# A change to a kernel

A Trainium2 kernel in raw Bass. Each change is traced through the code before it is run; then its result is given, and at the end why.

## The inputs

From the reference program:

~~~python
D_MODEL = 1024
BATCH = 1
SEQ = 256
DEPTH = 1
HEAD_DIM = 64
RMS_EPS = 1e-6
NEG_INF = -1e30
ATTN_SCALE = HEAD_DIM ** -0.5
POOL_WIDTH = 512
POOL_GROUPS = 4
POOL_GROUP_DIM = POOL_WIDTH // POOL_GROUPS
POOL_WINDOWS = (2, 4, 8, 16)
SWA_Q_HEADS = 8
SWA_KV_HEADS = 2
SWA_GROUP = SWA_Q_HEADS // SWA_KV_HEADS
SWA_WINDOW = 128
SWA_BLOCK = 128
SWA_WIDTH = SWA_Q_HEADS * HEAD_DIM
SWA_KV_WIDTH = SWA_KV_HEADS * HEAD_DIM
MOBA_HEADS = 8
MOBA_BLOCK = 256
MOBA_TOPK = 3
MOBA_Q_CHUNK = 64
MOBA_WIDTH = MOBA_HEADS * HEAD_DIM
N_BRANCH = 3
IN_SIZES = (POOL_WIDTH, POOL_WIDTH,
            SWA_WIDTH, SWA_KV_WIDTH, SWA_KV_WIDTH, SWA_WIDTH,
            MOBA_WIDTH, MOBA_WIDTH, MOBA_WIDTH, MOBA_WIDTH,
            N_BRANCH * D_MODEL)
IN_WIDTH = sum(IN_SIZES)
DEPTH_2 = 2
CHUNK = 64
LEFT_CHUNKS = 8
BAND_CHUNKS = LEFT_CHUNKS + 1
BAND = BAND_CHUNKS * CHUNK
MIX_WIDTH = D_MODEL
RWKV_WIDTH = MIX_WIDTH // 2
ATT_WIDTH = MIX_WIDTH - RWKV_WIDTH
DECAY_LORA = 64
def setup_inputs(seed=0):
    out = dict(first_inputs(seed))
    for name, value in second_inputs(seed + 1).items():
        if name != "x":
            out[name + "_2"] = value
    return out
def setup_inputs(seed=0):
    import zlib
    import numpy as np
    out = dict(_drawn_inputs(seed))
    spreads = {}
    factors = {'sink_logits': 8.0,
     'l0_a0_2': 3.565,
     'l0_k_k_2': 4.249,
     'l0_lnx_b_2': 6.618,
     'l1_pw1_b_2': 6.966,
     'l1_dw_b_2': 3.564,
     'l1_ln_b_2': 7.48,
     'l1_pw2_b_2': 4.721}
    for name, (base, spread) in spreads.items():
        noise = np.random.default_rng([zlib.crc32(name.encode()), seed]).standard_normal(out[name].shape)
        drawn = base * np.exp(spread * noise) if base else spread * noise
        out[name] = __import__('jax').numpy.asarray(drawn.astype(out[name].dtype))
    for name, factor in factors.items():
        out[name] = (out[name] * factor).astype(out[name].dtype)
    return out
~~~

## The kernel

This version passes the check below. Parts that the changes do not touch are left out, as marked.

~~~python
from contextlib import ExitStack
import math
import numpy as np
import concourse.bass as bass
from concourse import mybir
F32 = mybir.dt.float32
F32R = mybir.dt.float32r
ALU = mybir.AluOpType
ACT = mybir.ActivationFunctionType
AX_X = mybir.AxisListType.X
P = 128
T = 256
# ... lines 13 to 18 left out
UNIT = 2048
RAWS, WBUFS = 4, 3
# ... lines 21 to 33 left out
def shape_constants():
# ... lines 35 to 61 left out
    for w in POOL_WINDOWS:
        put(f"late{w}", ((i <= j) & (j < i + w)) / w - (i == j))
# ... lines 64 to 98 left out
def plan():
# ... lines 100 to 126 left out
    norm("n0")
# ... lines 128 to 234 left out
GAIN = {"n0": "norm_g", "n2": "l0_norm_mix_2", "f0": "l0_norm_ffn_2", "n4": "l1_norm_mix_2",
        "f1": "l1_norm_ffn_2"}
def build(nc, A, consts_d, ext_d, out_d):
# ... lines 238 to 249 left out
    with ctx:
# ... lines 251 to 253 left out
        def E(name):
            if name not in sems:
                sems[name] = ctx.enter_context(nc.semaphore(name))
            return sems[name]
        raw = sb("raw", [P, RAWS, UNIT])
        wh = sb("wh", [P, WBUFS, UNIT], F32R)
        wl = sb("wl", [P, WBUFS, UNIT], F32R)
# ... lines 261 to 317 left out
        late = pool_m[:, 1024:1536]
# ... lines 319 to 347 left out
        tset = [[half for pair in places for half in (pair[:, 0:512], pair[:, 512:1024])]
# ... lines 349 to 407 left out
        def _(sp):
# ... lines 409 to 411 left out
            for n in range(NU):
# ... lines 413 to 416 left out
                if n >= RAWS:
                    sp.wait_ge(E("lo_split"), n - RAWS + 1)
                sp.dma_start(raw[:, n % RAWS, :].rearrange("p (j n) -> p j n", n=cols),
# ... lines 420 to 427 left out
        def _(pool):
# ... lines 429 to 519 left out
            nc.gpsimd.tensor_tensor(acc[:, 2:4, :], acc[:, 2:4, :], rest2, ALU.subtract).then_inc(E("ln_pool_centred"), 1)
# ... lines 521 to 524 left out
        def _(act):
# ... lines 526 to 533 left out
            def split(u):
                if u >= NU:
                    return
                act.wait_ge(E(f"unit_loaded{u % RAWS}"), 16 * (u // RAWS + 1))
                if u >= WBUFS:
                    wait_unit_used(act, u - WBUFS)
                nc.scalar.activation(wh[:, u % WBUFS, :], raw[:, u % RAWS, :], ACT.Copy).then_inc(E("hi_split"), 1)
            def next_unit():
                split(unit[0] + 2)
                unit[0] += 1
            def copy_out(dst, name, cols=512, scale=1.0):
# ... lines 545 to 548 left out
                nc.scalar.activation(dst, src, ACT.Copy, scale=scale).then_inc(empty(name), 1)
            def squares(residual=None, gain=False, order=None):
                if order:
                    pass
                elif residual is None or residual.startswith("dn"):
                    order = [(0, 0), (0, 1), (1, 0), (1, 1)]
                else:
                    order = [(0, 0), (1, 0), (0, 1), (1, 1)]
                for t, c in order:
                    if residual is None:
                        act.wait_ge(E(f"x_loaded{t}"), 16)
                    else:
                        wait_empty(act, f"{residual}_{2 * t + c}" if residual.startswith("dn") else f"{residual}{c}_{t}")
                    nc.scalar.activation(scratch[:, t * DM + c * 512:t * DM + c * 512 + 512],
                                         xn[:, t, 512 * c:512 * c + 512], ACT.Square, scale=DM ** -0.5,
                                         accum_out=SS[:, 2 * t + c:2 * t + c + 1]).then_inc(E("squares_summed"), 1)
                    if gain:
                        act.wait_ge(E("gained"), 2 * c + t + 1)
                        h = slice(t * DM + c * 512, t * DM + c * 512 + 512)
                        nc.scalar.activation(slot(6, 2)[:, h], gained[:, h], ACT.Square, scale=DM ** -0.5,
                                             accum_out=SSG[:, 2 * t + c:2 * t + c + 1]).then_inc(E("squares_summed"), 1)
            def split_norm(tag, qs=range(4)):
                for q in qs:
                    wait_full(act, f"{tag}_t{q}")
                    for i in range(2):
                        k = 2 * q + i
                        nc.scalar.activation(xh[:, k, :], bank(f"{tag}_t{q}")[:, i * T:(i + 1) * T], ACT.Copy,
                                             scale=vcol(GAIN[tag], k)).then_inc(E("norm_hi"), 1)
            def silu_tanh(name, k):
                wait_empty(act, f"{name}_0"), wait_empty(act, f"{name}_1")
                if k >= 2:
                    act.wait_ge(E("silu_done"), k - 1)
                nc.scalar.activation(chunks(thb[:, k % 2, 0:512]), sz[k // 2][:, 2 * (k % 2):2 * (k % 2) + 2, :], ACT.Tanh,
                                     scale=0.5).then_inc(E("silu_tanh"), 1)
            def split_y(chunk, n, use):
                k = ysplit[0]
                ysplit[0] += 1
                wait_empty(act, use)
                nc.scalar.activation(yh[:, chunk:chunk + n, :], chunks(ytmp[:, k % 2, 0:n * T]), ACT.Copy)\
                    .then_inc(E("y_hi"), 1)
            def exps(a):
                act.wait_ge(E("neg_max"), a + 1)
                k = a % 8
                m = NMAX[:, 2 * k:2 * k + 2]
                for i, (lo, hi) in enumerate(((0, P), (P, 384))):
                    nc.scalar.activation(att[:, a % 2, lo:hi], att[:, a % 2, lo:hi], ACT.Exp, bias=m[:, i:i + 1],
                                         accum_out=DEN[:, 2 * k + i:2 * k + i + 1]).then_inc(E("exp_done"), 1)
                if a < 8:
                    nc.scalar.activation(ES[:, 2 * k:2 * k + 2], m, ACT.Exp, bias=sinkb[:, a:a + 1])\
                        .then_inc(E("exp_done"), 1)
            def heads_step(s, n):
                pair = s // 2
                if s % 2 == 0 and s:
                    for a in (2 * pair - 2, 2 * pair - 1):
                        wait_full(act, f"pt{a}")
                        if a >= 2:
                            wait_full(act, f"o{a // 2 - 1}")
                        nc.scalar.activation(ptb[:, a % 2, :], bank(f"pt{a}")[:, 0:384], ACT.Copy).then_inc(empty(f"pt{a}"), 1)
                if s % 2 and s < n:
                    exps(s)
                next_unit()
                if s % 2 == 0 and s < n:
                    exps(s)
                if s % 2 and s > 1:
                    split_y(3 + pair, 1, f"o{pair - 1}")
            def heads_moved(s, base, n):
                pair = (base + s) // 2
                if s % 2 == 0 and s:
                    for a in (2 * pair - 2, 2 * pair - 1):
                        wait_full(act, f"pt{a}")
                        wait_full(act, f"o{a // 2 - 1}")
                        nc.scalar.activation(ptb[:, a % 2, :], bank(f"pt{a}")[:, 0:384], ACT.Copy).then_inc(empty(f"pt{a}"), 1)
                elif s > 1:
                    wait_full(act, f"o{pair - 1}")
                    nc.scalar.activation(yh[:, 3 + pair - base // 2, :], bank(f"o{pair - 1}")[:, 0:T], ACT.Copy)\
                        .then_inc(E("o_hi"), 1)
            act.dma_start(vrows[0:8, :], vec("norm_g").rearrange("(k c) -> k c", c=P)).then_inc(E("norm_g_loaded"), 16)
# ... lines 626 to 632 stand in the diff
            next_unit()
            copy_out(ax[:, 0, :], "ax0")
            copy_out(ax[:, 1, :], "ax1")
            next_unit()
            silu_tanh("az0", 0)
            next_unit()
            wait_full(act, "vec1")
            mark(nc.scalar.activation(dwt[:, :], bank("vec1")[:, 0:TAP_GROUPS * 32], ACT.Copy))
            nc.scalar.activation(vt[:, 8:NVROWS], bank("vec1")[:, 256 + 8:256 + NVROWS], ACT.Copy)\
                .then_inc(empty("vec1"), 1)
            wait_empty(act, "vec1")
            a, b = VROW["pool_scale"], VROW["l0_w0_2"]
            mark(nc.scalar.activation(HSCALE, vt[:, a:a + 4], ACT.Copy, scale=0.5))
            mark(nc.scalar.activation(HW0, vt[:, b:b + 4], ACT.Copy, scale=0.5))
            mark(nc.scalar.activation(HA0, vt[:, b + 4:b + 8], ACT.Copy, scale=0.5))
            b = VROW["l1_pw1_b_2"]
            mark(nc.scalar.activation(hb, vt[:, b + 8:b + 16], ACT.Copy, scale=0.5))
            b = VROW["l1_ln_w_2"]
            mark(nc.scalar.activation(hln, vt[:, b:b + 16], ACT.Copy, scale=0.5))
            b = VROW["l0_shift_mu_2"]
            nc.scalar.activation(omu, vt[:, b:b + 14], ACT.Copy, scale=-1.0, bias=1.0).then_inc(E("vec_cols_ready"), 1)
            silu_tanh("az1", 1)
            for i in range(2):
                copy_out(pooled[:, 2 * i:2 * i + 2, :], f"pool{i}")
            for i in range(2):
                split_y(2 * i, 2, f"mix{i}")
            for i in range(2):
                next_unit()
            next_unit()
            wait_full(act, "bkv")
            for g in range(2):
                r = slice(g * HD, (g + 1) * HD)
                nc.scalar.activation(bk[r, g, :], bank("bkv")[r, 0:T], ACT.Copy).then_inc(E("keys_out"), 1)
            nc.scalar.activation(bvt, bank("bkv")[:, T:2 * T], ACT.Copy).then_inc(empty("bkv"), 1)
            act.wait_ge(E("keys_out"), 2)
            for g in range(2):
                act.dma_start(bk[(1 - g) * HD:(2 - g) * HD, g, :], bk[g * HD:(g + 1) * HD, g, :])\
                    .then_inc(E("keys_doubled"), 16)
            act.wait_ge(E("sinks_loaded"), 16)
            heads = iter(range(18))
            def step():
                s = next(heads, None)
                if s is None:
                    next_unit()
                else:
                    heads_step(s, 16)
            next_unit()
            for i in range(2):
                if i == 0:
                    copy_out(bv, "bv", 256)
                step()
                silu_tanh(f"bz{i}", 2 + i)
            for i in range(4):
                step()
            step()
            copy_out(cv[:, 0, :], "cv0")
            copy_out(cv[:, 1, :], "cv1")
            step()
            for i in range(2):
                step()
                silu_tanh(f"cz{i}", 4 + i)
            def merged_hi(first, end):
                for k in range(first, end):
                    act.wait_ge(E("merged"), k // 2 + 1)
                    nc.scalar.activation(xh[:, k, :], merged[:, k, :], ACT.Copy, scale=0.5).then_inc(E("merged_hi"), 1)
            for m in range(3):
                for i in range(4):
                    step()
                    wait_empty(act, f"g{m}_{i}_0"), wait_empty(act, f"g{m}_{i}_1")
                    nc.scalar.activation(gate[:, 2 * i:2 * i + 2, :], gate[:, 2 * i:2 * i + 2, :], ACT.Tanh, scale=0.5)\
                        .then_inc(E("gate_tanh"), 1)
                for i in range(2):
                    if m == 2 and i == 1:
                        merged_hi(0, 4)
# ... lines 707 to 710 left out
            split_norm("n2", (0, 1))
            next_unit()
            squares("wo", gain=True)
            split_norm("n2", (2, 3))
            act.wait_ge(E("shift_zeroed"), 4)
            for n, u in enumerate(RW_ORDER):
# ... lines 717 to 720 left out
                for j in range(2):
                    nc.scalar.activation(thb[:, n % 2, 257 * j + 1:257 * j + 257], scaled_rows[n % 2][:, j * T:(j + 1) * T],
                                         ACT.Copy, scale=vcol("l0_shift_mu_2", 2 * u + j)).then_inc(E("mu_part"), 1)
# ... lines 724 to 741 left out
                elif n == 2:
                    act.wait_ge(E("rows_mixed"), 3)
                    for c in range(4):
                        mark(nc.scalar.activation(chunks(kk)[:, c, :], kT[:, c, :], ACT.Copy, scale=vcol("l0_k_k_2", c)))
# ... lines 746 to 772 left out
            for pair in range(2):
                for i, (name, who) in enumerate(INVERSE):
                    for g in (2 * pair, 2 * pair + 1):
# ... lines 776 to 779 left out
                        if name == "AV":
                            wait_full(act, use)
                            tt, par = divmod(g, 2)
                            nc.scalar.activation(Z[:, 1, tt, par::2, :],
                                                 bank(use)[:, 0:256].rearrange("p (h d) -> p h d", h=4), ACT.Copy)\
# ... lines 785 to 796 left out
            def half(t):
                return slice(t * P, (t + 1) * P)
            def group_squares(t):
                wait_empty(act, f"gm{t}")
                nc.scalar.activation(ysq[:, :, half(t)], centred[:, :, half(t)], ACT.Square).then_inc(E("gn_squares"), 1)
            def group_deviation(t):
                wait_full(act, f"gv{t}")
                nc.scalar.activation(group_sd[:, half(t)], bank(f"gv{t}")[:, 0:P], ACT.Sqrt, scale=1.0 / HD, bias=EPSG)\
                    .then_inc(empty(f"gv{t}"), 1)
            copy_out(YT[:, :, half(0)], "y0")
            group_squares(0)
            copy_out(YT[:, :, half(1)], "y1")
            group_deviation(0)
            group_squares(1)
            def rwkv_high(t):
                act.wait_ge(E("rwkv_out"), t + 1)
                nc.scalar.activation(yh[:, 0:4, half(t)], centred[:, :, half(t)], ACT.Copy).then_inc(E("rwkv_hi"), 1)
# ... lines 814 to 818 left out
            def ffn(tag, k0, residual):
                split_norm(tag)
                squares(residual)
                for i in range(FF_STEPS + 1):
                    if i < FF_STEPS:
                        next_unit()
                        k = k0 + i
                        for t in range(2):
                            wait_full(act, f"up{tag}_{i}_{t}")
                            nc.scalar.activation(thb[:, k % 2, t * T:(t + 1) * T], bank(f"up{tag}_{i}_{t}")[:, T:2 * T], ACT.Copy)\
# ... lines 829 to 832 left out
                        nc.scalar.activation(yh[:, 2 * (i % 3):2 * (i % 3) + 2, :], chunks(ytmp[:, k % 2, :]), ACT.Copy)\
# ... lines 834 to 838 left out
            split_norm("n4", (0, 1))
            squares("dnf0", order=((0, 1), (1, 1)))
            split_norm("n4", (2, 3))
# ... lines 842 to 861 left out
            nc.scalar.activation(ln_shift, bank("lnc")[:, 0:T], ACT.Copy, scale=2.0 / DM).then_inc(empty("lnc"), 1)
# ... lines 863 to 877 left out
            nc.scalar.activation(ln_rest, bank("lnm")[:, 0:T], ACT.Copy, scale=1.0 / DM).then_inc(empty("lnm"), 1)
# ... lines 879 to 888 left out
            def ln_hi(n, first, count):
                act.wait_ge(E("ln_silu"), n + 1)
                nc.scalar.activation(xh[:, first:first + count, :], lnsq[:, first:first + count, :], ACT.Copy, scale=0.5)\
# ... lines 892 to 921 left out
            nc.scalar.activation(xn[:, 1, 512:DM], xn[:, 1, 512:DM], ACT.Copy, scale=RSTD[:, 1:2]).then_inc(E("end_scaled"), 1)
# ... lines 923 to 925 left out
        def _(dve):
# ... lines 927 to 935 left out
            def split(u):
                if u >= NU:
                    return
                dve.wait_ge(E("hi_split"), u + 1)
                if u >= WBUFS:
                    wait_unit_used(dve, u - WBUFS)
                nc.vector.tensor_tensor(wl[:, u % WBUFS, :], raw[:, u % RAWS, :], wh[:, u % WBUFS, :].bitcast(F32),
                                        ALU.subtract).then_inc(E("lo_split"), 1)
            def next_unit():
                split(unit[0] + 2)
                unit[0] += 1
            def next_unit_half(i):
                u, h = unit[0] + 2, slice(i * UNIT // 2, (i + 1) * UNIT // 2)
                if i == 0:
                    dve.wait_ge(E("hi_split"), u + 1)
                    wait_unit_used(dve, u - WBUFS)
                ins = nc.vector.tensor_tensor(wl[:, u % WBUFS, h], raw[:, u % RAWS, h], wh[:, u % WBUFS, h].bitcast(F32),
                                              ALU.subtract)
                if i:
                    ins.then_inc(E("lo_split"), 1)
# ... lines 956 to 989 left out
            def split_norm(tag, qs=range(4)):
                for q in qs:
                    xsplits[0] += 2
                    dve.wait_ge(E("norm_hi"), xsplits[0])
                    for i in range(2):
                        k = 2 * q + i
                        ins = nc.vector.scalar_tensor_tensor(
                            out=xl[:, k, :], in0=bank(f"{tag}_t{q}")[:, i * T:(i + 1) * T], scalar=vcol(GAIN[tag], k),
                            in1=xh[:, k, :].bitcast(F32), op0=ALU.mult, op1=ALU.subtract)
                        if i:
                            ins.then_inc(empty(f"{tag}_t{q}"), 1)
                        else:
                            mark(ins)
# ... lines 1003 to 1005 left out
                    nc.vector.reduce_sum(dst[:, t, :], bank(f"{name}_{t}").rearrange("p (w t) -> p t w", w=2), AX_X)\
                        .then_inc(empty(f"{name}_{t}"), 1)
            def sz_pair(k):
                return sz[k // 2][:, 2 * (k % 2):2 * (k % 2) + 2, :]
            def silu(k):
                dve.wait_ge(E("silu_tanh"), k + 1)
                nc.vector.scalar_tensor_tensor(out=sz_pair(k), in0=chunks(thb[:, k % 2, 0:512]), scalar=1.0, in1=sz_pair(k),
                                               op0=ALU.add, op1=ALU.mult).then_inc(E("silu_done"), 1)
            def split_y(chunk, n):
                k = ysplit[0]
                ysplit[0] += 1
                dve.wait_ge(E("y_hi"), k + 1)
                nc.vector.tensor_tensor(yl[:, chunk:chunk + n, :], chunks(ytmp[:, k % 2, 0:n * T]),
                                        yh[:, chunk:chunk + n, :].bitcast(F32), ALU.subtract).then_inc(E("y_lo"), 1)
            def scores(a):
                k = a % 8
                buf = att[:, a % 2, :]
                wait_full(dve, f"sc{a}")
                if a >= 2:
                    wait_full(dve, f"pt{a - 2}")
                src = bank(f"sc{a}")
                if a < 16:
                    mask = const("mask_swa" if a < 8 else "mask_causal")
                    nc.vector.scalar_tensor_tensor(out=buf, in0=src[:, 0:384], scalar=SCALE, in1=mask, op0=ALU.mult,
                                                   op1=ALU.add).then_inc(empty(f"sc{a}"), 1)
                else:
                    b = band[:, a - 16, :]
                    mark(nc.vector.scalar_tensor_tensor(out=buf[:, 0:P], in0=src[:, 0:P], scalar=SCALE,
                                                        in1=b[:, P - 1::-1], op0=ALU.mult, op1=ALU.add))
                    nc.vector.scalar_tensor_tensor(out=buf[:, P:384], in0=src[:, P:384], scalar=SCALE,
                                                   in1=b[:, T - 1::-1], op0=ALU.mult, op1=ALU.add)\
                        .then_inc(empty(f"sc{a}"), 1)
                wait_empty(dve, f"sc{a}")
                mark(nc.vector.reduce_max(ES[:, 2 * k:2 * k + 1], buf[:, 0:P], AX_X))
                mark(nc.vector.reduce_max(ES[:, 2 * k + 1:2 * k + 2], buf[:, P:384], AX_X))
                sync()
                if a < 8:
                    nc.vector.tensor_scalar(NMAX[:, 2 * k:2 * k + 2], ES[:, 2 * k:2 * k + 2], sinkb[:, a:a + 1], -1.0,
                                            ALU.max, ALU.mult).then_inc(E("neg_max"), 1)
                else:
                    nc.vector.tensor_scalar(NMAX[:, 2 * k:2 * k + 2], ES[:, 2 * k:2 * k + 2], -1.0, None, ALU.mult)\
                        .then_inc(E("neg_max"), 1)
            def probabilities(a):
                k = a % 8
                dve.wait_ge(E("exp_done"), exps_done(a))
                den = DEN[:, 2 * k:2 * k + 2]
                if a < 8:
                    mark(nc.vector.tensor_tensor(den, den, ES[:, 2 * k:2 * k + 2], ALU.add))
                    sync()
                mark(nc.vector.reciprocal(den, den))
                sync()
                for i, (lo, hi) in enumerate(((0, P), (P, 384))):
                    nc.vector.tensor_scalar(att[:, a % 2, lo:hi], att[:, a % 2, lo:hi], den[:, i:i + 1], None, ALU.mult)\
                        .then_inc(E("probs_ready"), 1)
            def heads_out(s, base):
                pair = (base + s) // 2 - 1
                if base == 0:
                    k = ysplit[0]
                    wait_full(dve, f"o{pair}")
                    nc.vector.scalar_tensor_tensor(out=ytmp[:, k % 2, 0:T], in0=bank(f"o{pair}")[:, 0:T], scalar=0.5,
                                                   in1=sz[1 + pair // 4][:, pair % 4, :], op0=ALU.mult, op1=ALU.mult)\
                        .then_inc(empty(f"o{pair}"), 1)
                    split_y(4 + pair, 1)
                else:
                    c = 4 + pair - base // 2
                    dve.wait_ge(E("o_hi"), pair - base // 2 + 1)
                    nc.vector.tensor_tensor(yl[:, c, :], bank(f"o{pair}")[:, 0:T], yh[:, c, :].bitcast(F32),
                                            ALU.subtract).then_inc(empty(f"o{pair}"), 1)
            def heads_step(s, base, n):
                if s % 2 == 0:
                    if s < n:
                        scores(base + s), scores(base + s + 1)
                elif s > 1:
                    heads_out(s, base)
            def heads_after(s, base, n):
# ... lines 1081 to 1089 stand in the diff
                next_unit()
                wide_sum(sz_pair(i), f"az{i}")
                silu(i)
            dve.wait_ge(E("vec_cols_ready"), 1)
            dve.wait_ge(E("consts_loaded"), 16)
            for i in range(2):
                wait_full(dve, f"mix{i}")
                for j in range(2):
                    g = 2 * i + j
                    ins = nc.vector.scalar_tensor_tensor(
                        out=ytmp[:, i, j * T:(j + 1) * T], in0=bank(f"mix{i}")[:, j * T:(j + 1) * T],
                        scalar=HSCALE[:, g:g + 1], in1=sz[0][:, g, :], op0=ALU.mult, op1=ALU.mult)
                    if j:
                        ins.then_inc(empty(f"mix{i}"), 1)
                    else:
                        mark(ins)
                split_y(2 * i, 2)
            for i in range(2):
                next_unit()
                wide_sum(bq[:, 2 * i:2 * i + 2, :], f"bq{i}")
            next_unit()
            head = [0]
            def step():
                if head[0] < 18:
                    heads_step(head[0], 0, 16)
            def after():
                next_unit()
                heads_after(head[0], 0, 16)
                head[0] += 1
            next_unit()
            for i in range(2):
                wide_sum(sz_pair(2 + i), f"bz{i}")
                step()
                after()
                if i:
                    silu(2)
            for name, dst in (("cq", cq), ("ck", ck)):
                for i in range(2):
                    wide_sum(dst[:, 2 * i:2 * i + 2, :], f"{name}{i}")
                    step()
                    after()
                    if (name, i) == ("cq", 0):
                        silu(3)
            for i in range(2):
                step()
                after()
            for i in range(2):
                wide_sum(sz_pair(4 + i), f"cz{i}")
                step()
                after()
                if i:
                    silu(4)
            def merged_lo(first, end):
                for k in range(first, end):
                    dve.wait_ge(E("merged_hi"), k + 1)
                    nc.vector.scalar_tensor_tensor(out=xl[:, k, :], in0=merged[:, k, :], scalar=0.5,
                                                   in1=xh[:, k, :].bitcast(F32), op0=ALU.mult, op1=ALU.subtract)\
                        .then_inc(E("merged_lo"), 1)
            for m in range(3):
                for i in range(4):
                    wide_sum(gate[:, 2 * i:2 * i + 2, :], f"g{m}_{i}")
                    step()
                    after()
                    if m == i == 0:
                        silu(5)
                for i in range(2):
                    if m == 2 and i == 1:
                        merged_lo(0, 4)
                    for j in range(2):
                        q = 2 * i + j
                        name = f"pr{m}_{q}"
                        wait_full(dve, name)
                        dve.wait_ge(E("gate_tanh"), 4 * m + q + 1)
                        dst = merged[:, 2 * q:2 * q + 2, :] if m == 0 else chunks(thb[:, q % 2, 0:512])
                        nc.vector.scalar_tensor_tensor(out=dst, in0=gate[:, 2 * q:2 * q + 2, :], scalar=1.0,
# ... lines 1165 to 1178 left out
            def add_residual(tag, units=((0, 1), (2, 3)), gain=False, norm=None):
                for c in range(2):
                    for _ in units[c]:
                        next_unit()
                    if norm and c:
                        split_norm(norm, (0, 1))
# ... lines 1185 to 1209 left out
            split_norm("n2", (2, 3))
# ... lines 1211 to 1227 left out
            for n, u in enumerate(RW_ORDER):
# ... lines 1229 to 1257 left out
                elif n == 3:
                    dve.wait_ge(E("cumulated"), 1)
                    nc.vector.tensor_tensor(Pprev, Lc, LD, ALU.subtract).then_inc(E("prev_log"), 1)
# ... lines 1261 to 1264 left out
                elif n == 5:
                    for i in range(2):
                        h = slice(512 * i, 512 * i + 512)
# ... lines 1268 to 1275 left out
            for c in range(4):
                mark(nc.vector.tensor_scalar(chunks(rk)[:, c, :], chunks(aT)[:, c, :], 1.0, vcol("l0_k_a_2", c),
                                             ALU.subtract, ALU.mult))
# ... lines 1279 to 1409 left out
            def half(ap, t):
                return chunks(ap)[:, :, t * P:(t + 1) * P]
            def centre(t):
                wait_full(dve, f"gm{t}")
                wait_empty(dve, f"y{t}")
                nc.vector.scalar_tensor_tensor(out=centred[:, :, t * P:(t + 1) * P], in0=bank(f"gm{t}").rearrange("p (c t) -> p c t", c=4),
                                               scalar=-1.0 / HD, in1=half(LD, t), op0=ALU.mult, op1=ALU.add)\
# ... lines 1417 to 1427 left out
            def gate_and_shift(t):
                y = centred[:, :, t * P:(t + 1) * P]
                wait_empty(dve, f"gv_b{t}")
                mark(nc.vector.tensor_tensor(y, y, half(gT, t), ALU.mult))
                sync()
                nc.vector.tensor_tensor(y, y, half(bonus, t), ALU.add).then_inc(E("rwkv_out"), 1)
            def rwkv_low(t):
                dve.wait_ge(E("rwkv_hi"), t + 1)
                r = slice(t * P, (t + 1) * P)
                nc.vector.tensor_tensor(yl[:, 0:4, r], centred[:, :, r], yh[:, 0:4, r].bitcast(F32), ALU.subtract)\
# ... lines 1438 to 1457 left out
            split_norm("f0", (0, 1))
            add_quarter(1, 1)
            split_norm("f0", (2, 3))
            next_unit()
            def ffn(tag, k0):
                for i in range(FF_STEPS + 1):
                    if i < FF_STEPS:
# ... lines 1465 to 1467 left out
                        for t in range(2):
                            name = f"up{tag}_{i}_{t}"
                            dve.wait_ge(E("hidden_low_rows"), 2 * k + t + 1)
                            cols = slice(t * T, (t + 1) * T)
# ... lines 1472 to 1477 left out
                        nc.vector.tensor_tensor(yl[:, 2 * (i % 3):2 * (i % 3) + 2, :], chunks(hid),
                                                yh[:, 2 * (i % 3):2 * (i % 3) + 2, :].bitcast(F32), ALU.subtract)\
# ... lines 1480 to 1496 left out
            split_norm("n4", (0, 1))
# ... lines 1498 to 1502 left out
            split_norm("n4", (2, 3))
# ... lines 1504 to 1547 left out
            for k in range(2):
                nc.vector.tensor_tensor(pair(k), pair(k), on_pairs(ln_shift), ALU.subtract).then_inc(E("ln_centred"), 1)
            for c in range(4):
                ins = nc.vector.tensor_scalar(ln_late[:, c, :], ln_shift, vcol("l1_dw_b_2", 4 + c), None, ALU.subtract)
# ... lines 1552 to 1556 left out
            def late_out(use, first, n):
                wait_full(dve, use)
                nc.vector.scalar_tensor_tensor(out=acc[:, first:first + n, :], in0=chunks(bank(use)[:, 0:n * T]), scalar=0.5,
                                               in1=ln_late[:, first - 4:first - 4 + n, :], op0=ALU.mult, op1=ALU.subtract)\
# ... lines 1561 to 1574 left out
            def centre(k):
                nc.vector.tensor_tensor(pair(k), pair(k), on_pairs(ln_rest), ALU.subtract).then_inc(E("ln_centred"), 1)
            wait_full(dve, "lnv")
            dve.wait_ge(E("ln_mean_sq"), 1)
            nc.vector.scalar_tensor_tensor(out=lnsd, in0=bank("lnv")[:, 0:T], scalar=1.0 / DM, in1=ln_mean_sq, op0=ALU.mult,
                                           op1=ALU.subtract).then_inc(empty("lnv"), 1)
# ... lines 1581 to 1599 left out
            def ln_lo(n, first, count):
                dve.wait_ge(E("ln_hi"), n + 1)
                nc.vector.scalar_tensor_tensor(out=xl[:, first:first + count, :], in0=lnsq[:, first:first + count, :], scalar=0.5,
                                               in1=xh[:, first:first + count, :].bitcast(F32), op0=ALU.mult,
                                               op1=ALU.subtract).then_inc(E("ln_lo"), 1)
# ... lines 1605 to 1625 left out
            split_norm("f1", (2, 3))
# ... lines 1627 to 1631 left out
            def end_add(n):
                name, cols = f"end{n}", slice(512 + T * n, 512 + T * n + T)
# ... lines 1634 to 1660 left out
        def _(pe):
# ... lines 1662 to 1684 left out
            def arrived(u):
                assert u == unit[0], (u, unit)
                unit[0] += 1
                pe.wait_ge(E("hi_split"), u + 1)
                pe.wait_ge(E("lo_split"), u + 1)
            def w_views(u, cols):
                return (wh[:, u % WBUFS, :].rearrange("p (j n) -> p j n", n=cols),
                        wl[:, u % WBUFS, :].rearrange("p (j n) -> p j n", n=cols))
            def t_unit(name, source=None, halves=False, between=None):
                u = unit[0]
                arrived(u)
                h, l = w_views(u, 256)
                out = take(name)
                order = [(t, k) for t in range(2) for k in range(KC)]
                if halves:
                    order = [(t, 4 * i + k) for i in range(2) for t in range(2) for k in range(4)]
                for t, k in order:
                    if between and (t, k) == (1, 0):
                        between()
                    if t == 0:
                        wait_chunk(source, k)
                    c = slice(t * P, (t + 1) * P)
                    ins = three(out[:, t * T:(t + 1) * T], h[:, k, c], l[:, k, c], xh[:, k, :], xl[:, k, :],
                                k == 0 and not (halves and t), (t, k) == order[-1] or (not halves and k == KC - 1))
                give(ins, name)
            def wide_unit(name, source=None, between=None):
                u = unit[0]
                arrived(u)
                h, l = w_views(u, 256)
                outs = [take(f"{name}_{t}") for t in range(2)]
                order = [(t, k) for t in range(2) for k in range(KC)]
                if source:
                    order = [(t, 4 * i + k) for i in range(2) for t in range(2) for k in range(4)]
                for t, k in order:
                    if between and (t, k) == (1, 0):
                        between()
                    if t == 0:
                        wait_chunk(source, k)
                    c = slice(t * P, (t + 1) * P)
                    mm(outs[t], h[:, k, c], x2[:, k, :, :].rearrange("p w t -> p (w t)"), start=k == 0, stop=False)
                    ins = mm(outs[t][:, 0:T], l[:, k, c], xh[:, k, :], start=False, stop=k == KC - 1)
                    if k == KC - 1:
                        give(ins, f"{name}_{t}")
            def th_unit(names, chunk):
                u = unit[0]
                arrived(u)
                h, l = w_views(u, 512)
                for t in range(4):
                    if t % 2 == 0:
                        out = take(names[t // 2])
                    for k in range(4):
                        c = slice(t * P, (t + 1) * P)
                        ins = three(out[:, (t % 2) * T:(t % 2 + 1) * T], h[:, k, c], l[:, k, c], yh[:, chunk + k, :],
                                    yl[:, chunk + k, :], k == 0, k == 3)
                    if t % 2:
                        give(ins, names[t // 2])
            def nat_unit(names, half, ah=xh, al=xl, source=None, turn=None, part=None):
                turn = half if turn is None else turn
                u = unit[0]
                if part != 1:
                    arrived(u)
                else:
                    u -= 1
                h, l = w_views(u, 512)
                order = [(s, k) for s in (range(NT) if part is None else (part,)) for k in range(4)]
                if source == "ln":
                    order = [(s, k) for k in range(4) for s in range(NT)]
                for s, k in order:
                    if k == 0 and not turn:
                        take(names[s])
                    c, rows = 4 * half + k, slice(s * P, (s + 1) * P)
                    if s == 0:
                        wait_chunk(source, c)
                    ins = three(bank(names[s]), ah[:, c, rows], al[:, c, rows], h[:, k, :], l[:, k, :],
                                turn == 0 and k == 0, turn == 1 and k == 3)
                    if turn and k == 3:
                        give(ins, names[s])
                if not turn and part != 0:
                    ins.then_inc(E("unit_summed"), 1)
            def first_units(names, half):
                u = unit[0]
                unit[0] += 1
                h, l = w_views(u, 512)
                pe.wait_ge(E("hi_split"), u + 1)
# ... lines 1769 to 1777 stand in the diff
                            wait_chunk("n0", c)
                        for s in range(NT):
                            ins = mm(outs[s], left[:, c, s * P:(s + 1) * P], right[:, k, :], start=(half, term, k) == (0, 0, 0),
                                     stop=(half, term, k) == (1, 2, 3))
                            if (half, term, k) == (1, 2, 3):
                                give(ins, names[s])
                if not half:
                    ins.then_inc(E("unit_summed"), 1)
            def proj_out(tag, ah, al, source=None, norm=None):
                for c in range(2):
                    for half in range(2):
                        nat_unit((f"{tag}{c}_0", f"{tag}{c}_1"), half, ah, al, None if c else source)
                        if norm and c and not half:
                            row_transposes(norm, tag, 0)
                if norm and norm != "n2":
                    row_transposes(norm, tag, 1)
            rows_scaled = [0]
            def norm_transposes(tag):
                for s in range(NT):
                    rows_scaled[0] += 1
                    pe.wait_ge(E("rows_scaled"), rows_scaled[0])
                    for q in range(4):
                        out = take(f"{tag}_t{q}") if s == 0 else bank(f"{tag}_t{q}")
                        for i in range(2):
                            k = 2 * q + i
                            ins = nc.tensor.transpose(out[:, i * T + s * P:i * T + s * P + P],
                                                      scratch[:, s * DM + k * P:s * DM + k * P + P], ident)
                        if s:
                            give(ins, f"{tag}_t{q}")
            def row_transposes(tag, residual, c):
                for q in (2 * c, 2 * c + 1):
                    out = take(f"{tag}_t{q}")
                    for s in range(NT):
                        if tag == "n2":
                            pe.wait_ge(E("gained"), 2 * c + s + 1)
                        else:
                            wait_empty(pe, f"dnf0_{2 * s + c}" if tag == "n4" else f"{residual}{c}_{s}")
                        rows = gained[:, s * DM:(s + 1) * DM] if tag == "n2" else xn[:, s, :]
                        for i in range(2):
                            k = 2 * q + i
                            ins = nc.tensor.transpose(out[:, i * T + s * P:i * T + s * P + P], rows[:, k * P:k * P + P], ident)
                    give(ins, f"{tag}_t{q}")
            def heads_step(s, base, n):
                first = (base + s) // 2 * 2
                if s % 2 == 0 and s:
                    for a in (first - 2, first - 1):
                        pe.wait_ge(E("probs_ready"), 2 * (a + 1))
                        out = take(f"pt{a}")
                        for i in range(3):
                            ins = nc.tensor.transpose(out[:, i * P:(i + 1) * P], att[:, a % 2, i * P:(i + 1) * P], ident)
                        give(ins, f"pt{a}")
                if s % 2 == 0 and s < n:
                    outs = [take(f"sc{first + par}") for par in range(2)]
                    for r in range(2):
                        for par in range(2):
                            q, k, _ = head_views(first + par)
                            if r == 0:
                                mm(outs[par][:, 0:P], q[:, 0:P], k[:, 0:P], start=True, stop=True)
                            else:
                                give(mm(outs[par][:, P:384], q[:, P:T], k, start=True, stop=True), f"sc{first + par}")
                if s % 2 and s > 1:
                    for a in (first - 2, first - 1):
                        wait_empty(pe, f"pt{a}")
                    name = f"o{first // 2 - 1}"
                    out = take(name)
                    for r in range(2):
                        for par in range(2):
                            a = first - 2 + par
                            h = a % 8
                            o = out[HD * par:HD * par + HD, 0:T]
                            _, _, v = head_views(a)
                            p = ptb[:, par, :]
                            if r == 0:
                                mm(o, v[:, 0, :], p[:, 0:T], start=True, stop=False)
# ... lines 1852 to 1860 left out
            norm_transposes("n0")
# ... lines 1862 to 1877 left out
            for i in range(2):
                out = take(f"pool{i}")
                for j in range(2):
# ... lines 1881 to 1884 left out
                    ins = mm(o[:, P:T], ax[:, 1, g * P:(g + 1) * P], late[:, g * P:(g + 1) * P], start=False, stop=True)
# ... lines 1886 to 1919 left out
            for half in range(2):
                nat_unit(("cv0", "cv1"), half)
# ... lines 1922 to 1959 left out
            for n, u in enumerate(RW_ORDER):
# ... lines 1961 to 1967 left out
                elif n == 1:
                    pe.wait_ge(E("lora_loaded"), 48)
                    pe.wait_ge(E("xw_tanh"), 1)
                    for i in range(2):
                        outs = [take(f"z{i}"), take(f"a{i}")]
                        for j in range(2):
                            c = 2 * i + j
                            last = [mm(out[:, j * T:(j + 1) * T], lora[rows, m, c * P:(c + 1) * P], xwa[rows, :],
                                       start=True, stop=True)
                                    for out, rows, m in ((outs[0], slice(0, 64), 0), (outs[1], slice(64, 128), 1))]
# ... lines 1978 to 2068 left out
            def attention_part(c, s, ks):
# ... lines 2070 to 2074 left out
                rows = slice(s * P, (s + 1) * P)
# ... lines 2076 to 2079 left out
            def rwkv_part(c, s, ks=range(4)):
# ... lines 2081 to 2086 left out
                rows = slice(s * P, (s + 1) * P)
# ... lines 2088 to 2119 left out
            for c in range(NCH):
                tt, pb = c // 4, 32 * (c % 4)
                rows = slice(pb, pb + C)
                def state_mm(left, right, start):
                    def one(p, par):
                        h = 2 * p + par
                        hc = slice(h * HD, (h + 1) * HD)
# ... lines 2127 to 2198 left out
            def ffn(tag, k0):
                def down(u, j, quarters):
# ... lines 2201 to 2203 left out
                    for s, c in quarters:
                        b, name, rs = 4 + 2 * s + c, f"dn{tag}_{2 * s + c}", slice(s * P, (s + 1) * P)
# ... lines 2206 to 2209 left out
                        for k in range(2):
                            cs = slice(512 * c, 512 * c + 512)
# ... lines 2212 to 2216 left out
                def narrow_end(u, j):
                    h, l = w_views(u, DM)
                    buf, rs = 2 * (j % 3), slice(P, 2 * P)
                    for n in range(2):
                        out, cs = take(f"end{n}")[:, 0:T], slice(512 + T * n, 512 + T * n + T)
# ... lines 2222 to 2252 left out
            def conv_half(i, j, use, first, last):
                out = take(use) if first else bank(use)
                cols = slice(0, T) if first else slice(T, 2 * T)
# ... lines 2256 to 2314 left out
~~~

## The check

Each version is built for the chip and then run in the instruction-level simulator with its race detector on. The run must end, and the outputs must be finite and agree with the reference within bounds. A version can fail by a data race, a semaphore race, a deadlock, NaN or inf, wrong values, a read of memory that it has not written, or a refusal by the build. The simulator fills memory that was never written with NaN and refuses most reads of bytes that still belong to an earlier tile.

## Change 1, to the kernel above

~~~diff
--- before.py
+++ after.py
@@ -626,7 +626,8 @@
             copy_out(vt[:, 0:8], "vec0", 8)
             wait_empty(act, "vec0")
             squares()
-            split(0)
+            act.wait_ge(E("unit_loaded0"), 16)
+            nc.scalar.activation(wh[:, 0, 0:UNIT // 2], raw[:, 0, 0:UNIT // 2], ACT.Copy).then_inc(E("hi_split"), 1)
             split_norm("n0")
             split(1)
             next_unit()
@@ -1081,9 +1082,18 @@
                 if s < n:
                     probabilities(base + s)
             first_rows()
-            split(0)
-            split_norm("n0")
+            late = slice(UNIT // 2, UNIT)
+            dve.wait_ge(E("unit_loaded0"), 16)
+            nc.vector.tensor_copy(wh[:, 0, late], raw[:, 0, late]).then_inc(E("late_hi"), 1)
+            dve.wait_ge(E("hi_split"), 1)
+            nc.vector.tensor_tensor(wl[:, 0, 0:UNIT // 2], raw[:, 0, 0:UNIT // 2], wh[:, 0, 0:UNIT // 2].bitcast(F32),
+                                    ALU.subtract).then_inc(E("first_lo"), 1)
+            dve.wait_ge(E("late_hi"), 1)
+            nc.vector.tensor_tensor(wl[:, 0, late], raw[:, 0, late], wh[:, 0, late].bitcast(F32),
+                                    ALU.subtract).then_inc(E("lo_split"), 1)
+            split_norm("n0", (0, 1))
             split(1)
+            split_norm("n0", (2, 3))
             next_unit()
             next_unit()
             for i in range(2):
@@ -1769,9 +1779,11 @@
                 outs = [bank(name) if half else take(name) for name in names]
                 for term, (left, right) in enumerate(((xh, h), (xh, l), (xl, h))):
                     if term == 1:
-                        pe.wait_ge(E("lo_split"), u + 1)
+                        pe.wait_ge(E("lo_split" if half else "first_lo"), u + 1)
                     for k in range(4):
                         c = 4 * half + k
+                        if (half, k) == (0, 2) and term < 2:
+                            pe.wait_ge(E(("late_hi", "lo_split")[term]), 1)
                         if term == 0:
                             pe.wait_ge(E("norm_hi"), c + 1)
                         elif term == 2:
~~~

### Trace

1. The hunks in order.
 - ACT: `split(0)` becomes a wait on `unit_loaded0` and a Copy of columns 0 to 1023 of `raw[:, 0]` into `wh[:, 0]`, incrementing `hi_split`.
 - DVE: `split(0)` becomes four parts: a copy of columns 1024 to 2047 into `wh` (`late_hi`), the low part of the first half (`first_lo`), a wait, and the low part of the late half (`lo_split`).
 - DVE: `split_norm("n0")` is cut into (0, 1) and (2, 3), with `split(1)` between them.
 - PE, `first_units`: term 1 of half 0 waits on `first_lo`. New waits at k = 2 of half 0 are on `late_hi` (term 0) and `lo_split` (term 1).

2. Does the column cut match what the PE reads? `w_views(u, 512)` views 2048 columns as j = 0..3 of 512. k = 0, 1 cover 0 to 1023 and k = 2, 3 cover 1024 to 2047. `UNIT // 2` is 1024, so no matmul straddles the cut.

3. PE trip half 0, u = 0.
 - Term 0: `pe.wait_ge(E("hi_split"), u + 1)` waits for 1, which the ACT half copy gives. k = 0, 1 read `wh` 0..1023. At k = 2 the wait `late_hi` >= 1 covers 1024..2047, and k = 3 follows on the same queue.
 - Term 1: `first_lo` >= 1 covers `wl` 0..1023. k = 2 waits `lo_split` >= 1, which is the late `tensor_tensor`.
 - Term 2 reads `h` again, all of it already waited for. `term < 2` leaves the pair index inside ("late_hi", "lo_split").

4. PE trip half 1, u = 1. The waits are `hi_split` >= 2 and `lo_split` >= 2. ACT gives 1 for the half copy and 2 for `split(1)`. DVE gives 1 for the late low part and 2 for `split(1)`. Since each unit still makes one increment of each, middle and last units keep their `u + 1` counts.

5. Could `first_units` run with half 0 on a unit above 0, so that `first_lo` >= u + 1 is never met? Its calls are not printed. The start flag (0, 0, 0) and stop flag (1, 2, 3) describe one group over two units. `copy_out(ax...)` follows ACT `split(0)`, `split(1)` and the first two `next_unit()` calls (units 2 and 3), with `az0` later. The 512 x 1024 weight is 524288 elements, two units of 128 x 2048. So half 0 is unit 0, called once, and `first_lo` = 1 suffices.

6. Who writes `wh[:, 0]` and who may overwrite it? ACT and DVE write disjoint halves from the same `raw` slot. DVE reads the ACT half after `dve.wait_ge(E("hi_split"), 1)`. It reads its own half after `dve.wait_ge(E("late_hi"), 1)`, a wait that is needed because the Trainium skill's Vector page says the drain does not make a same-engine read after write safe. Unit 3 reuses slot 0: `if u >= WBUFS: wait_unit_used(act, u - WBUFS)` waits for PE's use of unit 0. PE got there only after `late_hi`, `first_lo` and `lo_split` 1, so both DVE reads of `wh[:, 0]` and the DVE write precede ACT's overwrite.

7. Is `raw[:, 0]` released too early? Unit 4 waits `lo_split` >= 1 (`n - RAWS + 1`). Readers of the slot ahead of the late subtraction, which reads it too and increments `lo_split`, are these:
 - the ACT half copy, ordered by `hi_split` 1 into DVE and then `lo_split`;
 - the DVE copy, ordered by the `late_hi` wait;
 - the `first_lo` subtraction, with no wait between it and the late subtraction.
 For the last, the Trainium skill's Vector page describes an engine whose next op does not start until the pipe has emptied. The stale-read warning there concerns a write not yet visible, whereas here the earlier op only has to finish its reads before the later op completes. That closes the read side.

8. Does the new DVE wait on `unit_loaded0` >= 16 meet increments of another load? The next load on that semaphore is unit 4, which needs `lo_split` 1. DVE increments that after its own wait, and also after `hi_split` 1, so after ACT's wait. Only unit 0's 16 can meet either wait, and 16 is the full count of the DMA.

9. Can the new DVE order hang? `split(1)` on DVE waits `hi_split` >= 2. ACT issues that after its whole `split_norm("n0")`, which waits on the four `n0_t` banks being full. `norm_transposes` takes all four banks in the s = 0 pass and gives them in the s = 1 pass, and needs `rows_scaled`, which comes before the new lines in `first_rows()`. ACT never waits here for DVE to empty `n0_t2` or `n0_t3`. If a PE `take` in `first_units` waits for such a bank, DVE still proceeds, since ACT needs nothing from those matmuls. No cycle forms.

10. Do the split `qs` calls keep their counts? `xsplits` goes 2, 4, then 6, 8, against `norm_hi` increments 1..8 by ACT. `xl` 0..3 is ready before `split(1)` and `xl` 4..7 after. PE's half 0, term 2 needs only chunks 0..3 and half 1 needs 4..7. The body of `wait_chunk` is left out, but the sequence of writes and releases within `n0` is unchanged.

11. Are the new operands legal? `tensor_copy` reads F32 SBUF and writes a [128, 1024] slice of `wh`, an F32R SBUF tensor. DVE already writes F32R through `wl`, and the Trainium skill says the engine computes in FP32 and lists cast with copy. Would the copy round as ACT's Copy does? The pages do not spell out F32R rounding on DVE. If it rounds, `raw - wh` gives the same kind of remainder. If it did not, the remainder would be zero and half of unit 0 would lose its low part. This is a residual risk, with the output dtype pointing to a conversion.

12. Does the local name `late` hide `late = pool_m[:, 1024:1536]`? The assignment is local to the DVE function. The matrix is used in the PE function at `late[:, g * P:(g + 1) * P]`, a separate scope. Printed DVE code otherwise uses `late_out` and `ln_late`, which are different names. SBUF does not grow, and two semaphores are added. The total cannot be formed from the printed lines.

13. Weighing. Every new access is covered. The riskiest is PE's read of the DVE-written late half of `wh`, closed by `pe.wait_ge(E(("late_hi", "lo_split")[term]), 1)` at k = 2. The raw slot reuse is closed by `lo_split` coming from the last DVE reader. What remains is the F32R rounding of the DVE copy and unseen lines. The forecast is that the version passes.

Verdict before the run: it passes the check (chance of passing: 88 in 100).

### Result

The version passed the check. It also gave the right result on a Trainium2 chip.

## Why change 1 passed

A near version failed with a semaphore race:

~~~text
SemaphoreRace: Activation (I-531) increments semaphore 166:hi_split from 1 to 2 and is not ordered after DVE (I-1792)'s wait for it >= 1, which can be met by DVE (I-1788) (incremented it to 1) and also by this update: on hardware the wait may pass after either.
~~~

From that version to this one:

~~~diff
--- before.py
+++ after.py
@@ -628,5 +628,5 @@
             squares()
             act.wait_ge(E("unit_loaded0"), 16)
-            nc.scalar.activation(wh[:, 0, 0:UNIT // 2], raw[:, 0, 0:UNIT // 2], ACT.Copy).then_inc(E("first_hi"), 1)
+            nc.scalar.activation(wh[:, 0, 0:UNIT // 2], raw[:, 0, 0:UNIT // 2], ACT.Copy).then_inc(E("hi_split"), 1)
             split_norm("n0")
             split(1)
@@ -1085,9 +1085,9 @@
             late = slice(UNIT // 2, UNIT)
             dve.wait_ge(E("unit_loaded0"), 16)
-            nc.vector.tensor_copy(wh[:, 0, late], raw[:, 0, late]).then_inc(E("hi_split"), 1)
-            dve.wait_ge(E("first_hi"), 1)
+            nc.vector.tensor_copy(wh[:, 0, late], raw[:, 0, late]).then_inc(E("late_hi"), 1)
+            dve.wait_ge(E("hi_split"), 1)
             nc.vector.tensor_tensor(wl[:, 0, 0:UNIT // 2], raw[:, 0, 0:UNIT // 2], wh[:, 0, 0:UNIT // 2].bitcast(F32),
                                     ALU.subtract).then_inc(E("first_lo"), 1)
-            dve.wait_ge(E("hi_split"), 1)
+            dve.wait_ge(E("late_hi"), 1)
             nc.vector.tensor_tensor(wl[:, 0, late], raw[:, 0, late], wh[:, 0, late].bitcast(F32),
                                     ALU.subtract).then_inc(E("lo_split"), 1)
@@ -1776,5 +1776,5 @@
                 unit[0] += 1
                 h, l = w_views(u, 512)
-                pe.wait_ge(E("hi_split" if half else "first_hi"), u + 1)
+                pe.wait_ge(E("hi_split"), u + 1)
                 outs = [bank(name) if half else take(name) for name in names]
                 for term, (left, right) in enumerate(((xh, h), (xh, l), (xl, h))):
@@ -1784,5 +1784,5 @@
                         c = 4 * half + k
                         if (half, k) == (0, 2) and term < 2:
-                            pe.wait_ge(E(("hi_split", "lo_split")[term]), 1)
+                            pe.wait_ge(E(("late_hi", "lo_split")[term]), 1)
                         if term == 0:
                             pe.wait_ge(E("norm_hi"), c + 1)
~~~

The easiest place to break was the split of one producer into two. Unit 0's high part used to come from ACT alone; now ACT writes columns 0 to 1023 of `wh[:, 0]` and DVE writes 1024 to 2047. `hi_split` is also incremented by ACT's `split(1)`, so an increment of it by DVE, with a wait for >= 1 to prove it, is safe only if ACT's is ordered after that increment or after the wait that counts it.

The near version gave DVE's `tensor_copy` the increment of `hi_split` and ACT's half copy `first_hi`. ACT's `split(1)` waits for nothing that follows DVE's `tensor_copy` or DVE's wait on `hi_split` >= 1, so its increment could arrive before that wait passed. The message says exactly this: DVE (I-1788) or Activation (I-531) could meet the wait of DVE (I-1792), and the latter would not show that the late half was written.

In the passing version DVE's copy raises `late_hi`, which has one increment, and `dve.wait_ge(E("late_hi"), 1)` can be met by nothing else. ACT alone raises `hi_split`, in queue order: 1 for the half copy, 2 for `split(1)`. On PE, `late_hi` at k = 2 of term 0 and `first_lo`, then `lo_split`, in term 1 cover each half. The deciding rule, that a wait must not be met by a different unordered increment, comes from the message.

The trace in hindsight. The forecast was right. Steps 4 and 6 decided it: ACT alone gives `hi_split` 1 and 2, and DVE waits on its own `late_hi`. The trace never asked what would happen if both engines raised one semaphore, though step 8 made that test for `unit_loaded0`. Step 7 is wrong in two details. The `late_hi` wait does stand between the `first_lo` subtraction and the late one, although it waits for the DVE copy and does not order the `first_lo` subtraction. The Trainium skill's Vector page also adds that a next op which is not held starts earlier, so the emptied pipe is not a general rule and step 7's argument for that read rests on too broad a statement; the run passed with that order. Step 5 rested on the unprinted calls of `first_units`, step 10 on `wait_chunk`, and step 6 partly on `wait_unit_used`. Step 11 guessed at F32R rounding in DVE's copy; the simulator run and the right result on the chip settle that the copy is accepted and accurate enough, not how it rounds. Other schedules of the `raw[:, 0]` reuse in step 7 were not run.

To carry over. When work counted by one semaphore is divided between two engines, give the second engine's part its own semaphore, or check that each later increment from the other engine is ordered after the wait meant for that part or after the increments which that wait counts.
